# A change to a kernel

A Trainium2 kernel in raw Bass. Each change is traced through the code before it is run; then its result is given, and at the end why.

## The inputs

From the reference program:

~~~python
D_MODEL = 1024
BATCH = 1
SEQ = 512
DEPTH = 2
GRID_W = 64
EPS = 1e-6
A_HEADS = 8
A_KV_HEADS = 2
A_HEAD_DIM = 64
A_GROUP = A_HEADS // A_KV_HEADS
A_BLOCK = 128
ROPE_THETA = 10000.0
ROPE_FREQS = A_HEAD_DIM // 4
DN_HEADS = 8
DN_DK = 64
DN_DV = 64
DN_CONV_W = 5
DN_CHUNK = 64
D_FF = 2816
FFN_CONV_W = 3
N_BRANCH = 2
A_Q = A_HEADS * A_HEAD_DIM
A_KV = A_KV_HEADS * A_HEAD_DIM
DN_QK = DN_HEADS * DN_DK
DN_V = DN_HEADS * DN_DV
SPLIT_SIZES = (A_Q, A_KV, A_KV, DN_QK, DN_QK, DN_V, 2 * DN_HEADS, 2 * DN_HEADS, DN_V, N_BRANCH * D_MODEL)
N_IN = A_Q + 2 * A_KV + 2 * DN_QK + 2 * DN_V + 4 * DN_HEADS + N_BRANCH * D_MODEL
N_MEM = 256
HEAD_DIM = 128
RET_HEADS = D_MODEL // (2 * HEAD_DIM)
RET_DK = HEAD_DIM
RET_DV = HEAD_DIM
RET_CHUNK = 128
ROPE_BASE = 10000.0
HG_HEADS = D_MODEL // (2 * HEAD_DIM)
HG_DK = HEAD_DIM
HG_DV = HEAD_DIM
HG_CHUNK = 64
F_FLOOR = 1e-6
DSA_HEADS = D_MODEL // HEAD_DIM
DSA_HD = HEAD_DIM
DSA_BRANCHES = ((128, 1), (512, 4), (2048, 16))
def setup_inputs(seed=0):
    out = dict(first_inputs(seed))
    for name, value in second_inputs(seed + 1).items():
        if name != "x":
            out[name + "_2"] = value
    return out
def setup_inputs(seed=0):
    import zlib
    import numpy as np
    out = dict(_drawn_inputs(seed))
    spreads = {}
    factors = {'q_norm_g': 8.0,
     'k_norm_g': 8.0,
     'ev_ret_norm_g_2': 7.442,
     'ev_hg_norm_g_2': 7.356,
     'od_q_norm_g_2': 8.0,
     'od_k_norm_g_2': 8.0,
     'xa_norm_g_2': 8.0,
     'xa_mem_norm_g_2': 8.0,
     'xa_q_norm_g_2': 8.0,
     'xa_k_norm_g_2': 8.0,
     'ffn_conv_b_2': 8.0}
    for name, (base, spread) in spreads.items():
        noise = np.random.default_rng([zlib.crc32(name.encode()), seed]).standard_normal(out[name].shape)
        drawn = base * np.exp(spread * noise) if base else spread * noise
        out[name] = jnp.asarray(drawn.astype(out[name].dtype))
    for name, factor in factors.items():
        out[name] = (out[name] * factor).astype(out[name].dtype)
    return out
~~~

## The kernel

This version passes the check below. Parts that the changes do not touch are left out, as marked.

~~~python
from contextlib import ExitStack, contextmanager
import numpy as np
import concourse.bass as bass
from concourse import mybir
P = 128
D_MODEL, SEQ, DEPTH = 1024, 512, 2
KB = D_MODEL // P
NCH = SEQ // P
EPS = 1e-6
A_HEADS, A_KV, A_HD = 8, 2, 64
DN_HEADS, DN_D, DN_CONV_W = 8, 64, 5
D_FF = 2816
# ... lines 13 to 43 left out
def build(nc, w_k8, w_k12, w_k10, xT, memT, par, cst, even, odd, outT, scratch, stop=None, dump=None):
    F, R = mybir.dt.float32, mybir.dt.float32r
    ALU, ACT, AX = mybir.AluOpType, mybir.ActivationFunctionType, mybir.AxisListType
    MUL, ADD, SUB = ALU.mult, ALU.add, ALU.subtract
    ctx = ExitStack()
    with ctx:
        def sb(name, shape, dtype=F):
# ... lines 51 to 54 left out
        def sem(name):
            return ctx.enter_context(nc.semaphore(name))
        X = sb("X", [P, KB * SEQ])
        H_LO, = views(("H_LO", KB * SEQ))
        H = sb("H", [P, KB * SEQ])
        W_LO = views(*((f"W_LO{s}", SLAB_TILES * P) for s in range(SLOTS)))
        SLAB = [sb(f"SLAB{s}", [P, SLAB_TILES * P]) for s in range(SLOTS)]
        ACT_HI, ACT_LO, H_LO2, H_HI = views(("ACT_HI", 12 * SEQ), ("ACT_LO", 12 * SEQ), ("H_LO2", KB * SEQ),
                                            ("H_HI", KB * SEQ))
        ARENA = sb("ARENA", [P, 40 * SEQ])
        CONST = sb("CONST", [P, CST_N])
        PARAM = sb("PARAM", [P, PAR_N])
        SQ = sb("SQ", [P, 2 * SEQ])
        RT = sb("RT", [P, 2 * SEQ])
        QF, KF, VF = sb("QF", [P, SEQ]), sb("KF", [P, SEQ]), sb("VF", [P, SEQ])
        KTOK, VTOK = sb("KTOK", [P, SEQ]), sb("VTOK", [P, SEQ])
        W_HI = views(*((f"W_HI{s}", SLAB_TILES * P) for s in range(SLOTS)))
        WORK = sb("WORK", [P, 7168])
        GROW = sb("GROW", [16, SEQ])
        GTOK = sb("GTOK", [P, NCH * 48])
        COLS = sb("COLS", [P, 5 * 64])
        PC = sb("PC", [P, 5 * 16])
        STAT = sb("STAT", [P, 64])
        PSUM = ctx.enter_context(nc.psum_tensor("PSUM", [P, 8 * SEQ], F))
        BANK = [PSUM[:, b * SEQ:(b + 1) * SEQ] for b in range(8)]
        def A(i, n=SEQ):
            return ARENA[:, bass.ds(i * SEQ, n)]
        def blk(t, i, n=SEQ, w=SEQ):
            return t[:, bass.ds(i * w, n)]
        def C(name, j=0, n=None):
            a, w = CST[name]
            return CONST[:, a + j * P:a + j * P + (n or P)]
        def eps_col(m):
            return CONST[:, CST["eps"][0] + EPS_MULT.index(m):CST["eps"][0] + EPS_MULT.index(m) + 1]
        def G(name, j=0, w=1):
            return PARAM[:, bass.ds(j * 1 + PAR[name][0], w)]
        def tiles(ap, n):
            return ap.rearrange("p (n c) -> p n c", n=n)
        def spread(ap, n):
            return ap.unsqueeze(2).broadcast_to([ap.shape[0], ap.shape[1], n])
        def each(ap, n):
            return ap.unsqueeze(1).broadcast_to([ap.shape[0], n, ap.shape[1]])
        mm = nc.tensor.matmul
        par_in, x_in, mem_in, even_in, odd_in = (sem(n) for n in ("par_in", "x_in", "mem_in", "even_in", "odd_in"))
        slab_in = [sem(f"slab_in{s}") for s in range(SLOTS)]
        slab_split = [sem(f"slab_split{s}") for s in range(SLOTS)]
        h_hi, h_split = sem("h_hi"), sem("h_split")
        bank_full = [sem(f"bank_full{b}") for b in range(4)]
        bank_free = [sem(f"bank_free{b}") for b in range(4)]
        h_ready, out_done = sem("h_ready"), sem("out_done")
        sq_done, ss_done, rt_done = sem("sq_done"), sem("ss_done"), sem("rt_done")
        dve_step, act_step, pool_step = sem("dve_step"), sem("act_step"), sem("pool_step")
        tap_done, conv_done, silu_done, act_ready = (sem(n) for n in ("tap_done", "conv_done", "silu_done", "act_ready"))
        normed, rot_done, qk_ready, v_ready = sem("normed"), sem("rot_done"), sem("qk_ready"), sem("v_ready")
        tok_psum, tok_ready = sem("tok_psum"), sem("tok_ready")
# ... lines 110 to 115 stand in the diff
            "xt_psum", "tt", "ks", "r", "vn", "vz", "su", "s", "o", "oback", "osum", "y", "zero", "kd")}
        ev = {n: sem("ev_" + n) for n in (
            "lb", "lbe", "sc", "scm", "kv", "state", "o", "osum", "mean", "cen", "y", "f", "lnf", "cum", "diff", "e", "qk",
            "kl", "kd", "cumx", "xi")}
        od = {n: sem("od_" + n) for n in ("row", "row_psum", "rowc", "rows_out", "band_in", "band_used")}
        block = ctx.enter_context(nc.Block())
        class Need:
            def __init__(self):
                self.seen, self.turn, self.per = {}, None, {}
            def __call__(self, s, n=1):
                k = s.name
                self.seen[k] = self.seen.get(k, 0) + n
                if self.turn is None:
                    return self.seen[k]
                if k not in self.per:
                    raise AssertionError(f"{k} is not counted in this loop")
                return self.turn * self.per[k] + self.seen[k]
            skip = __call__
            @contextmanager
            def loop(self, eng, count, per):
                self.per = {s.name: n for s, n in per.items()}
                start = {k: self.seen.get(k, 0) for k in self.per}
                with eng.Fori(0, count) as i:
                    self.turn = i
                    yield i
                    self.turn = None
                moved = {k: self.seen.get(k, 0) - start[k] for k in self.per}
                assert moved == self.per, (moved, self.per)
                for k, n in self.per.items():
                    self.seen[k] = start[k] + n * count
                self.per = {}
        taken = {}
        def banks_taken(eng, need, stage):
            for b in range(4):
                eng.wait_ge(bank_free[b], taken[stage][b])
                need.seen[bank_free[b].name] = taken[stage][b]
        need_sp, need_pe, need_act, need_dve, need_pool = (Need() for _ in range(5))
        slot_free = [None] * SLOTS
        def gemm_sp(sp, src, first, slabs, width, halves=False):
            turns, rest = slabs // SLOTS, slabs % SLOTS
            bank = [2 * (s % 2) + 1 if halves else s for s in range(SLOTS)]
            per = 2 if halves else 1
            before = [need_sp.seen.get(bank_full[bank[s]].name, 0) + (s // 2 if halves else 0) for s in range(SLOTS)]
            def load(s, i):
                sp.dma_start(SLAB[s][:, 0:width * P],
                             src[bass.ds(i * SLOTS + (first + s), 1)].rearrange("o p n -> (o p) n")).then_inc(slab_in[s], 16)
            for s in range(SLOTS):
                if slot_free[s] is not None:
                    sp.wait_ge(*slot_free[s])
                load(s, 0)
            with sp.Fori(1, turns) as i:
                for s in range(SLOTS):
                    sp.wait_ge(bank_full[bank[s]], i * per + (before[s] + 1 - per))
                    load(s, i)
            for s in range(rest):
                sp.wait_ge(bank_full[bank[s]], before[s] + turns)
                load(s, turns)
            for s in range(SLOTS):
                slot_free[s] = (bank_full[bank[s]], before[s] + 1 + (turns - 1 + (s < rest)) * per)
            for b in range(4):
                need_sp.skip(bank_full[b], turns * per + (b < rest))
        def split_weights(pool, slabs, width=KB):
            need = need_pool
            def turn(count):
                for s in range(count):
                    raw, hi, lo = (t[s][:, 0:width * P] for t in (SLAB, W_HI, W_LO))
                    value = pool.to_reg(need(slab_in[s], 16))
                    apart(pool)
                    pool.wait_ge(slab_in[s], value)
                    nc.gpsimd.tensor_scalar(hi, raw, 1.0, 0.0, MUL, ADD).then_inc(pool_step, 1)
                    pool.wait_ge(pool_step, need(pool_step))
                    nc.gpsimd.tensor_tensor(lo, raw, hi.bitcast(F), SUB).then_inc(slab_split[s], 1)
            with need.loop(pool, slabs // SLOTS, {slab_in[s]: 16 for s in range(SLOTS)} | {pool_step: SLOTS}):
                turn(SLOTS)
            turn(slabs % SLOTS)
        def whole_slabs(slabs):
            for s in range(SLOTS):
                need_pool.skip(slab_in[s], 16 * (slabs // SLOTS))
        def gemm_pe(pe, slabs, rhs, kb=KB, n=SEQ, halves=False, ready=None, after=None):
            need = need_pe
            exact = isinstance(rhs, tuple)
            base = need.seen.get(ready.name, 0) if ready is not None else 0
            def turn(count, after=None):
                for s in range(count):
                    if exact:
                        pe.wait_ge(slab_split[s], need(slab_split[s]))
                        need.skip(slab_in[s], 16)
                    else:
                        pe.wait_ge(slab_in[s], need(slab_in[s], 16))
                    b = 2 * (s % 2)
                    for b, k0, k1 in ((b, 0, kb // 2), (b + 1, kb // 2, kb)) if halves else ((s, 0, kb),):
                        pe.wait_ge(bank_free[b], need(bank_free[b]))
                        out = BANK[b][:, 0:n]
                        for k in range(k0, k1):
                            w, w_hi, w_lo = (t[s][:, k * P:(k + 1) * P] for t in (SLAB, W_HI, W_LO))
                            if s == 0 and ready is not None:
                                pe.wait_ge(ready, base + k + 1)
                            if exact:
                                mm(out, w_hi, rhs[0](k), start=k == k0, stop=False)
                                mm(out, w_hi, rhs[1](k), start=False, stop=False)
                                last = mm(out, w_lo, rhs[0](k), start=False, stop=k == k1 - 1)
                            else:
                                last = mm(out, w, rhs(k), start=k == k0, stop=k == k1 - 1)
                        last.then_inc(bank_full[b], 1)
                    if after is not None:
                        after(s)
            per = {bank_free[b]: 2 if halves else 1 for b in range(4)} | {slab_in[s]: 16 for s in range(SLOTS)} | \
                ({slab_split[s]: 1 for s in range(SLOTS)} if exact else {})
            whole = slabs // SLOTS - (after is not None)
            if whole == 1:
                turn(SLOTS)
            elif whole:
                with need.loop(pe, whole, per):
                    turn(SLOTS)
            turn(SLOTS if after is not None else slabs % SLOTS, after)
            if ready is not None:
                need.skip(ready, kb)
# ... lines 233 to 236 left out
        def h_block(k):
            return blk(H, k)
# ... lines 239 to 244 left out
        def skip_banks(need, turns, banks=(0, 1, 2, 3), n=1):
            for b in banks:
                need.skip(bank_full[b], turns * n)
        def copy_out_act(act, turns, first, func=ACT.Copy, n=SEQ, last=4):
            need = need_act
            with need.loop(act, turns, {bank_full[b]: 1 for b in range(4)}) as i:
                for b in range(4):
                    value = act.to_reg(need(bank_full[b]))
                    apart(act)
                    act.wait_ge(bank_full[b], value)
                    nc.scalar.activation(A(i * 4 + (first + b), n), BANK[b][:, 0:n], func
                                         ).then_inc(bank_free[b], 1)
        def add_to_x_dve(dve, turns=range(KB // 4)):
            need = need_dve
            for i in turns:
                for b in range(4):
                    dve.wait_ge(bank_full[b], need(bank_full[b]))
                    xb = blk(X, i * 4 + b)
# ... lines 263 to 281 left out
        def squares_late(k):
            return A(12 + k)
        def h_hi_act(k, hi=H_HI):
            nc.scalar.activation(blk(hi, k), blk(H, k), ACT.Copy).then_inc(h_hi, 1)
# ... lines 286 to 297 left out
        def h_lo_dve(dve, k, lo, hi=H_HI):
            dve.wait_ge(h_hi, need_dve(h_hi))
            nc.vector.tensor_tensor(blk(lo, k), blk(H, k), blk(hi, k).bitcast(F), SUB).then_inc(h_split, 1)
# ... lines 301 to 316 left out
        def norms_act(act, *specs):
            need = need_act
            for c in specs:
                n = c["n"]
                def turn(i, count):
                    for s in range(count):
                        for j in range(c["per"]):
                            last = nc.scalar.activation(SQS[s][:, j * n:(j + 1) * n],
                                                        A(i * (2 * c["per"]) + (c["first"] + s * c["per"] + j), n), ACT.Square)
# ... lines 326 to 353 left out
        def norms_dve(dve, *specs):
            need = need_dve
            for c in specs:
                n = c["n"]
                def turn(i, count):
                    for s in range(count):
# ... lines 360 to 363 left out
                        for j in range(c["per"]):
                            x = A(i * (2 * c["per"]) + (c["first"] + s * c["per"] + j), n)
# ... lines 366 to 412 left out
        def attend_act(act, jobs, biased=False):
# ... lines 414 to 422 left out
            for t, job in enumerate(jobs):
# ... lines 424 to 426 left out
                nc.scalar.activation(PROBT[t % 2][:, 0:job["keys"]], TURNED[t % 2][:, 0:job["keys"]], ACT.Copy
# ... lines 428 to 468 left out
        def conv_act(act):
            need = need_act
            def silu(i, b):
# ... lines 472 to 474 left out
                nc.scalar.activation(A(i * 4 + (6 + b)), A(i * 4 + (6 + b)), ACT.Silu).then_inc(bank_free[b], 1)
            per = {bank_full[b]: 1 for b in range(4)} | {conv_done: 4}
            with need.loop(act, 3, per) as i:
                for b in range(4):
                    value = act.to_reg(need(bank_full[b]))
                    apart(act)
                    act.wait_ge(bank_full[b], value)
                    nc.scalar.activation(A(i * 4 + (6 + b)), BANK[b][:], ACT.Identity,
# ... lines 483 to 486 left out
        def conv_dve(dve):
# ... lines 488 to 500 left out
            skip_banks(need, 5)
            skip_banks(need, 1, (0, 1, 2))
        conv_name = [None]
        def w_in_pe(pe):
            split_pe_h()
            gemm_pe(pe, W_IN_SLABS, h_parts(H_LO2), ready=h_split)
# ... lines 507 to 511 left out
        def tail_act(act):
            for b, to in enumerate((4, 5, 22)):
                act.wait_ge(bank_full[b], need_act(bank_full[b]))
                nc.scalar.activation(A(to), BANK[b][:], ACT.Copy).then_inc(bank_free[b], 1)
# ... lines 516 to 532 left out
        def grid_act(act):
# ... lines 534 to 536 left out
            nc.scalar.activation(VTOK[:], BANK[2][:], ACT.Copy).then_inc(tok_ready, 1)
            norms_act(act, *grid_norms(delta_l[0]))
            norms_done(act)
            with need.loop(act, 4, attend_counts(GRID_JOBS)[1]) as b:
                attend_act(act, GRID_JOBS)
                nc.scalar.activation(A(b), BANK[7][:], ACT.Copy).then_inc(oc_done, 1)
        def grid_pe(pe):
# ... lines 544 to 550 left out
            rope_pe(pe, A(4))
# ... lines 552 to 554 left out
            with need.loop(pe, 4, per) as b:
                rope_pe(pe, A(b))
                pe.wait_ge(qk_ready, need(qk_ready))
                attend_pe(pe, GRID_JOBS)
        def grid_dve(dve, l):
# ... lines 560 to 562 left out
            rope_dve(dve, A(4), KF)
            c = attend_counts(GRID_JOBS)[2]
            with need.loop(dve, 4, c | {rot_done: 1, dve_step: c[dve_step] + 2}) as b:
                rope_dve(dve, A(b), QF)
# ... lines 567 to 600 left out
        def delta_prep_act(act):
# ... lines 602 to 612 left out
            nc.scalar.activation(tiles(GTOK[:], NCH), tiles(BANK[4], NCH)[:, :, 0:48], ACT.Copy).then_inc(dn["gtok"], 1)
            act.wait_ge(dn["cum_psum"], need(dn["cum_psum"]))
            nc.scalar.activation(cols64(CUM), BANK[5][:, 0:64], ACT.Copy)
# ... lines 616 to 618 left out
            nc.scalar.activation(GROW[:], BANK[6][0:16, :], ACT.Copy).then_inc(dn["grow"], 1)
# ... lines 620 to 639 left out
        def delta_prep_dve(dve, l):
# ... lines 641 to 650 left out
            nc.vector.tensor_tensor(cols64(E_REST), BANK[5][:, 64:128], cols64(CUM), SUB).then_inc(dn["cols"], 1)
# ... lines 652 to 665 left out
        def delta_act(act):
# ... lines 667 to 671 left out
            with need.loop(act, DN_HEADS // 2, per) as p:
                nc.scalar.activation(KF[:], A(p + 10), ACT.Copy)
                nc.scalar.activation(QF[:], A(p + 6), ACT.Copy).then_inc(qk_ready, 1)
                act.wait_ge(tok_psum, need(tok_psum))
                nc.scalar.activation(KTOK[:], BANK[4][:], ACT.Copy)
                nc.scalar.activation(VTOK[:], BANK[5][:], ACT.Copy).then_inc(tok_ready, 1)
# ... lines 678 to 683 left out
                for level in range(NL):
                    if level:
                        for d in range(2):
                            act.wait_ge(dn["x_psum"], need(dn["x_psum"]))
                            nc.scalar.activation(XS[d], pair2(BA[d]), ACT.Copy).then_inc(dn["x"], 1)
                    if level < NL - 1:
                        for d in range(2):
                            act.wait_ge(dn["tr_psum"], need(dn["tr_psum"]))
                            nc.scalar.activation(TM[d], pair2(BA[d]), ACT.Copy).then_inc(dn["t"], 1)
                for step in range(NCH):
                    for d in range(2):
                        n = step if d == 0 else NCH - 1 - step
                        act.wait_ge(dn["vn"], need(dn["vn"]))
                        for hh in range(2):
                            last = nc.scalar.activation(VNZ[d][:, hh * 192:hh * 192 + 64],
                                                        BANK[BA[d] + 1][:, hh * 64:hh * 64 + 64], ACT.Copy,
# ... lines 700 to 702 left out
                nc.scalar.activation(SQ[:, SEQ:], BANK[3][:], ACT.Copy).then_inc(dn["oback"], 1)
# ... lines 704 to 797 left out
        def delta_dve(dve, l):
# ... lines 799 to 802 left out
            with need.loop(dve, DN_HEADS // 2, per) as p:
# ... lines 804 to 812 left out
                for d in range(2):
                    dve.wait_ge(dn["gb"], need(dn["gb"]))
                    nc.vector.tensor_tensor(four(XS[d]), four(pair2(BA[d])), pc8_by_head(CUM, d), SUB).then_inc(dve_step, 1)
# ... lines 816 to 818 left out
                for d in range(2):
# ... lines 820 to 826 left out
                    nc.vector.tensor_tensor(tiles(TT[d], 8), each(C("ident"), 8), tiles(CT[d], 8), SUB
# ... lines 828 to 834 left out
                for level in range(1, NL):
                    for d in range(2):
                        dve.wait_ge(dn["xt_psum"], need(dn["xt_psum"]))
                        nc.vector.tensor_tensor(TT[d], TT[d], pair2(BB[d]), SUB).then_inc(dn["tt"], 1)
# ... lines 839 to 841 left out
                        dve.wait_ge(dn["ks"], need(dn["ks"]))
                        for hh in range(2):
                            c0, c1 = hh * 64, hh * 64 + 64
                            last = nc.vector.scalar_tensor_tensor(RR[d][:, c0:c1], BANK[BA[d]][:, c0:c1], pcol(NEG_EG, d, n, hh),
                                                                  VTOK[:, n * P + c0:n * P + c1], MUL, ADD)
                        last.then_inc(dn["r"], 1)
                    for d, n in enumerate(order):
                        dve.wait_ge(dn["su"], need(dn["su"]))
                        if step:
                            dve.wait_ge(dn["s"], need(dn["s"], 1))
                        for hh in range(2):
                            h0, h1 = hh * 64, hh * 64 + 64
                            last = nc.vector.scalar_tensor_tensor(ST[d][h0:h1, h0:h1], ST[d][h0:h1, h0:h1],
                                                                  pcol(E_TOT, d, n, hh, h0, h1), BANK[d][h0:h1, h0:h1], MUL, ADD)
                        last.then_inc(dn["s"], 1)
                need.skip(dn["s"], 2)
                dve.wait_ge(dn["oback"], need(dn["oback"]))
                nc.vector.tensor_tensor(QF[:], BANK[2][:], SQ[:, SEQ:], ADD).then_inc(dn["osum"], 1)
                dve.wait_ge(rt_done, need(rt_done))
                nc.vector.reciprocal(RT[:, 0:SEQ], RT[:, 0:SEQ]).then_inc(dve_step, 1)
                dve.wait_ge(dve_step, need(dve_step))
                nc.vector.scalar_tensor_tensor(KF[:], QF[:], G(f"dn_g{l}"), RT[:, 0:SEQ], MUL, MUL).then_inc(dve_step, 1)
                dve.wait_ge(dve_step, need(dve_step))
                nc.vector.tensor_tensor(A(p + 6), KF[:], A(p + 18), MUL).then_inc(dn["y"], 1)
        def delta_pool(pool):
            need = need_pool
            per = {dn["pc"]: 1, tok_ready: 1, dn["decay"]: 2, dn["lvl1"]: 2, dn["x_psum"]: 2 * (NL - 1), dn["y"]: 1}
            with need.loop(pool, DN_HEADS // 2, per) as p:
                nc.gpsimd.tensor_copy(VF[:], A(p + 14)).then_inc(v_ready, 1)
                nc.gpsimd.memset(WORK[:, 6912:7168], 0.0).then_inc(dn["zero"], 1)
                pool.wait_ge(dn["pc"], need(dn["pc"]))
                for d in range(2):
                    pool.wait_ge(dn["decay"], need(dn["decay"]))
                    nc.gpsimd.tensor_tensor(tiles(QKD[d], 8), tiles(XS[d], 8), each(C(INCL[d]), 8), MUL
                                            ).then_inc(dn["scaled"], 1)
                pool.wait_ge(tok_ready, need(tok_ready))
                for d in range(2):
                    last = nc.gpsimd.tensor_tensor(KD[d].rearrange("p (n h c) -> p n h c", n=NCH, h=2),
                                                   KTOK[:].rearrange("p (n h c) -> p n h c", n=NCH, h=2),
                                                   pc8(E_REST, d).unsqueeze(3).broadcast_to([P, NCH, 2, 64]), MUL)
                last.then_inc(dn["kd"], 1)
                for level in range(1, NL):
                    for d in range(2):
                        if level == 1:
                            pool.wait_ge(dn["lvl1"], need(dn["lvl1"]))
                        else:
                            pool.wait_ge(dn["x_psum"], need(dn["x_psum"]))
                        nc.gpsimd.tensor_tensor(tiles(CT[d], 8), tiles(AT[d], 8), each(C(LEV[d], level), 8), MUL
                                                ).then_inc(dn["ct"], 1)
                need.skip(dn["x_psum"], 2)
                pool.wait_ge(dn["y"], need(dn["y"]))
        def gates_pe(pe):
            need = need_pe
# ... lines 895 to 906 stand in the diff
                act.wait_ge(mixed_ready, need_act(mixed_ready))
                h_hi_act(k)
            skip_banks(need_act, 2)
        def gates_dve(dve, l):
# ... lines 911 to 917 stand in the diff
                for nb in range(4):
                    ya, yd = 2 * (nb % 2), 2 * (nb % 2) + 1
                    dve.wait_ge(bank_full[ya], need(bank_full[ya]))
                    nc.vector.tensor_tensor(QF[:], BANK[ya][:], A(i * 4 + (10 + nb)), MUL
                                            ).then_inc(bank_free[ya], 1)
                    dve.wait_ge(bank_full[yd], need(bank_full[yd]))
                    nc.vector.tensor_tensor(KF[:], BANK[yd][:], A(i * 4 + (18 + nb)), MUL
                                            ).then_inc(bank_free[yd], 1)
                    dve.wait_ge(bank_free[ya], need(bank_free[ya]))
                    dve.wait_ge(bank_free[yd], need(bank_free[yd]))
                    nc.vector.tensor_tensor(blk(H, i * 4 + nb), QF[:], KF[:], ADD).then_inc(mixed_ready, 1)
                    dve.wait_ge(mixed_ready, need(mixed_ready))
            for k in range(KB):
                h_lo_dve(dve, k, H_LO)
            add_to_x_dve(dve)
        GT, UP = [QF, KF], [VF, KTOK]
        def ffn_pe(pe, stage, last=False):
            split_pe_h()
            taken[f"up{stage}"] = [need_pe.seen[bank_free[b].name] + 1 for b in range(4)]
            for part, blocks in enumerate(FFN_PARTS):
                gemm_pe(pe, 2 * blocks, h_parts(H_LO), ready=None if part else h_split)
                gemm_pe(pe, KB, (rhs_of(ACT_HI), rhs_of(ACT_LO)), kb=blocks, ready=act_ready,
                        after=rms_between(pe, h_block) if part and not last else None)
            taken[f"ffn{stage}"] = [need_pe.seen[bank_free[b].name] + 1 for b in range(4)]
        def ffn_act(act, stage, conv, bias):
            need = need_act
            both = bias is None
            banks_taken(act, need, f"up{stage}")
            per = {bank_full[b]: 1 for b in range(4)} | {bank_free[b]: 1 for b in range(4)} | {act_ready: 2}
            first = 0
            for blocks in FFN_PARTS:
                with need.loop(act, blocks // 2, per) as i:
                    for s in range(2):
                        g, v = 2 * s, 2 * s + 1
                        value = act.to_reg(need(bank_full[g]))
                        apart(act)
                        act.wait_ge(bank_full[g], value)
                        if both:
                            nc.scalar.activation(GT[s][:], BANK[g][:], ACT.Identity, scale=G(conv, (i * 2 + (first + s)) * 6 + 1)
                                                 ).then_inc(tap_done, 1)
                            value = act.to_reg(need(bank_full[v]))
                            apart(act)
                            act.wait_ge(bank_full[v], value)
                            nc.scalar.activation(UP[s][:], BANK[v][:], ACT.Identity, scale=G(conv, (i * 2 + (first + s)) * 6 + 4)
                                                 ).then_inc(tap_done, 1)
                        else:
                            need.skip(bank_full[v])
                            nc.scalar.activation(GT[s][:], BANK[g][:], ACT.Identity, scale=G(conv, (i * 2 + (first + s)) * 3 + 2),
                                                 bias=G(bias, i * 2 + (first + s))).then_inc(tap_done, 1)
                        act.wait_ge(bank_free[g], need(bank_free[g]))
                        nc.scalar.activation(GT[s][:], GT[s][:], ACT.Silu if both else ACT.Gelu_apprx_tanh).then_inc(silu_done, 1)
                        need.skip(bank_free[v])
                        act.wait_ge(act_ready, need(act_ready))
                first += blocks
                skip_banks(need, KB // 4)
                for b in range(4):
                    need.skip(bank_free[b], KB // 4)
        def ffn_dve(dve, stage, conv, bias):
# ... lines 976 to 979 left out
            per = {tap_done: 4 if both else 2, dve_step: 8 if both else 4, silu_done: 2, bank_free[1]: 1, bank_free[3]: 1} | \
                ({} if both else {bank_full[1]: 1, bank_full[3]: 1, act_ready: 2})
            first = 0
            for blocks in FFN_PARTS:
                with need.loop(dve, blocks // 2, per) as i:
                    for s in range(2):
# ... lines 986 to 1003 left out
                        else:
                            dve.wait_ge(bank_full[v], need(bank_full[v]))
                            nc.vector.tensor_tensor(UP[s][:], GT[s][:], BANK[v][:], MUL).then_inc(bank_free[v], 1)
                            dve.wait_ge(bank_free[v], need(bank_free[v]))
                        hi, lo = blk(ACT_HI, i * 2 + s), blk(ACT_LO, i * 2 + s)
                        nc.vector.tensor_copy(hi, UP[s][:]).then_inc(dve_step, 1)
                        dve.wait_ge(dve_step, need(dve_step))
                        nc.vector.tensor_tensor(lo, UP[s][:], hi.bitcast(F), SUB).then_inc(act_ready, 1)
# ... lines 1012 to 1014 left out
                skip_banks(need, blocks // 2, (0, 1, 2, 3) if both else (0, 2))
# ... lines 1016 to 1034 left out
        def ret_act(act):
# ... lines 1036 to 1039 left out
            with need.loop(act, EV_HEADS, per) as h:
# ... lines 1041 to 1043 left out
                nc.scalar.activation(KTOK[:], BANK[4][:], ACT.Copy, scale=CONST[:, bass.ds(h + CST["zeta"][0], 1)])
                nc.scalar.activation(VTOK[:], BANK[5][:], ACT.Copy).then_inc(tok_ready, 1)
                act.wait_ge(ev["o"], need(ev["o"]))
                nc.scalar.activation(QF[:], BANK[2][:], ACT.Copy).then_inc(ev["osum"], 1)
# ... lines 1048 to 1051 left out
        def ret_pe(pe):
# ... lines 1053 to 1056 left out
            with need.loop(pe, EV_HEADS, per) as h:
                mm(BANK[0][:], C("rot_perm"), A(h), start=True, stop=True)
                mm(BANK[1][:], C("rot_perm"), A(h + 4), start=True, stop=True).then_inc(rot_done, 1)
# ... lines 1060 to 1086 left out
        def ret_dve(dve):
# ... lines 1088 to 1091 left out
            with need.loop(dve, EV_HEADS, per) as h:
                nc.vector.tensor_tensor(QF[:], A(h), E_("cosr", 0, SEQ), MUL)
                nc.vector.tensor_tensor(KF[:], A(h + 4), E_("cosr", 0, SEQ), MUL).then_inc(dve_step, 1)
# ... lines 1095 to 1108 left out
                nc.vector.tensor_tensor(KF[:], QF[:], BANK[3][:], SUB).then_inc(ev["cen"], 1)
# ... lines 1110 to 1114 left out
                nc.vector.tensor_tensor(blk(H, h), KF[:], A(h + 20), MUL).then_inc(ev["y"], 1)
                dve.wait_ge(ev["y"], need(ev["y"]))
        def ret_pool(pool):
            need = need_pool
            banks_taken(pool, need, "even")
            with need.loop(pool, EV_HEADS, {ev["y"]: 1}) as h:
                nc.gpsimd.tensor_copy(VF[:], A(h + 8)).then_inc(v_ready, 1)
                pool.wait_ge(ev["y"], need(ev["y"]))
        LB, OML = STAT[:, 16:20], STAT[:, 20:24]
        def bound_dve(dve):
# ... lines 1125 to 1132 left out
            for j in range(3):
                last = nc.vector.tensor_tensor(ex_[j], raw[j], mx, SUB)
# ... lines 1135 to 1157 left out
        def hgrn_act(act):
            need = need_act
            per = {ev["f"]: 1, ev["diff"]: NLV + 1, ev["kl"]: NLV, ev["cumx"]: 1, tok_psum: 1, ev["o"]: 1, ss_done: 1}
            with need.loop(act, EV_HEADS, per):
# ... lines 1162 to 1172 left out
                nc.scalar.activation(KTOK[:], BANK[6][:], ACT.Copy)
                nc.scalar.activation(VTOK[:], BANK[7][:], ACT.Copy).then_inc(tok_ready, 1)
                act.wait_ge(ev["o"], need(ev["o"]))
                nc.scalar.activation(VF[:], BANK[2][:], ACT.Copy)
# ... lines 1177 to 1214 left out
        def halves(t, b):
# ... lines 1216 to 1218 left out
        def hgrn_dve(dve):
# ... lines 1220 to 1223 left out
            with need.loop(dve, EV_HEADS, per) as h:
                nc.vector.tensor_scalar(SQ[:, 0:SEQ], A(h + 28), STAT[:, bass.ds(h + 20, 1)], STAT[:, bass.ds(h + 16, 1)],
# ... lines 1226 to 1236 left out
                def diff(level):
                    if level <= NLV:
                        lo, hi, edge = halves(CUMF, LEVELS[level - 1])
                        dlo, dhi, _ = halves(DIFF[(level - 1) % 2], LEVELS[level - 1])
                        nc.vector.tensor_tensor(dlo, edge, lo, SUB)
                        nc.vector.tensor_tensor(dhi, hi, edge, SUB).then_inc(ev["diff"], 1)
                    else:
                        end = tiles(CUMF, NCH)[:, :, P - 1:P].broadcast_to([P, NCH, P])
                        nc.vector.tensor_tensor(tiles(DIFF[NLV % 2], NCH), end, tiles(CUMF, NCH), SUB).then_inc(ev["diff"], 1)
# ... lines 1246 to 1273 left out
                nc.vector.tensor_tensor(blk(H, h + 4), KF[:], A(h + 24), MUL).then_inc(ev["y"], 1)
                dve.wait_ge(ev["y"], need(ev["y"]))
        def hgrn_pool(pool):
            need = need_pool
            need.skip(ev["sc"], EV_HEADS)
            with need.loop(pool, EV_HEADS, {ev["e"]: NLV + 1, ev["sc"]: NLV + 1, ev["y"]: 1, ev["f"]: 1}) as h:
                nc.gpsimd.tensor_copy(QF[:], A(h + 12)).then_inc(v_ready, 1)
                nc.gpsimd.tensor_copy(VF[:], A(h + 16)).then_inc(v_ready, 1)
# ... lines 1282 to 1317 left out
        def rows_act(act):
            need = need_act
            with need.loop(act, OD_HEADS, {od["row_psum"]: 1, od["rows_out"]: 16}) as h:
                act.wait_ge(od["row_psum"], need(od["row_psum"]))
                nc.scalar.activation(ROWC, PSUM[:, 4 * SEQ:4 * SEQ + TOEP_W], ACT.Copy).then_inc(od["rowc"], 1)
# ... lines 1323 to 1327 left out
        def dsa_pool(pool):
# ... lines 1329 to 1331 left out
            with need.loop(pool, OD_HEADS, {tok_ready: 1, od["band_used"]: 1}) as h:
                band = scratch[bass.ds(h, 1), P - 1:P - 1 + P * (TOEP_W - 1)].rearrange("o (p c) -> (o p) c", c=TOEP_W - 1)
                pool.dma_start(BAND, band[:, 0:SEQ]).then_inc(od["band_in"], 16)
                nc.gpsimd.tensor_copy(VF[:], A(h + 16)).then_inc(v_ready, 1)
                pool.wait_ge(tok_ready, need(tok_ready))
                pool.wait_ge(od["band_used"], need(od["band_used"]))
        def dsa_act(act):
# ... lines 1339 to 1343 left out
            with need.loop(act, OD_HEADS, per) as h:
                nc.scalar.activation(QF[:], A(h), ACT.Copy).then_inc(qk_ready, 1)
                act.wait_ge(tok_psum, need(tok_psum))
                nc.scalar.activation(VTOK[:], BANK[2][:], ACT.Copy).then_inc(tok_ready, 1)
                attend_act(act, OD_JOBS, True)
                nc.scalar.activation(blk(H, h), BANK[7][:], ACT.Copy).then_inc(h_ready, 1)
# ... lines 1350 to 1361 left out
        def dsa_dve(dve):
# ... lines 1363 to 1365 left out
            with need.loop(dve, OD_HEADS, attend_counts(OD_JOBS, True)[2] | {od["band_in"]: 16, od["band_used"]: 1}) as h:
                nc.vector.tensor_copy(KF[:], A(h + 8)).then_inc(qk_ready, 1)
# ... lines 1368 to 1381 left out
        def xa_act(act, l):
            need = need_act
            copy_out_act(act, 2, 8, n=N_MEM)
            rms_act(act, X, h_block, SEQ, f"mixed{l}", H_LO2)
# ... lines 1386 to 1391 left out
            with need.loop(act, XA_HEADS, per) as h:
                nc.scalar.activation(Q2[:], A(h * 2, 2 * SEQ), ACT.Copy).then_inc(qk_ready, 1)
                act.wait_ge(tok_psum, need(tok_psum))
                nc.scalar.activation(VTOK[:], BANK[2][:], ACT.Copy).then_inc(tok_ready, 1)
                attend_act(act, XA_JOBS)
                nc.scalar.activation(blk(H, h * 2), BANK[7][:], ACT.Copy).then_inc(h_ready, 1)
                nc.scalar.activation(blk(H, h * 2 + 1), BANK[3][:], ACT.Copy).then_inc(h_ready, 1)
            need.skip(h_ready, KB)
            act.wait_ge(h_ready, h_written[f"xa{l}"])
            for k in range(KB):
                h_hi_act(k, ACT_HI)
            skip_banks(need, 2)
# ... lines 1404 to 1406 left out
        def out_pe(pe):
            gemm_pe(pe, 4, h_parts(H_LO, ACT_HI), ready=h_split)
            rms_pe(pe, mem_square, N_MEM)
            need_pe.seen[h_split.name] -= KB
            gemm_pe(pe, 4, h_parts(H_LO, ACT_HI), ready=h_split)
        def out_act(act, l):
# ... lines 1413 to 1416 left out
            for k in range(KB):
                h_hi_act(k, ACT_HI)
            act.wait_ge(mem_in, 16 * (l + 1))
            rms_act(act, MEM, mem_square, N_MEM)
        def out_dve(dve, l):
            for k in range(KB):
                h_lo_dve(dve, k, H_LO, ACT_HI)
# ... lines 1424 to 1426 left out
        def xa_pe(pe, l):
            need = need_pe
            need_pe_h(pe)
            gemm_pe(pe, 8, rhs_of(MEMH, N_MEM), n=N_MEM)
            rms_pe(pe, h_block)
            gemm_pe(pe, 8, rhs_of(MEMH, N_MEM), n=N_MEM)
            split_pe_h()
            gemm_pe(pe, 8, h_parts(H_LO, H_LO2), ready=h_split)
# ... lines 1435 to 1448 left out
            gemm_pe(pe, 8, h_parts(H_LO, ACT_HI), ready=h_split, after=rms_between(pe, squares_late))
            taken[f"xa_done{l}"] = [need.seen[bank_free[b].name] + 1 for b in range(4)]
        def xa_dve(dve, l):
            need = need_dve
            skip_banks(need, 4)
            rms_dve(dve, X, H, SEQ, f"xa_g{l}", H_LO, H_LO2)
            skip_banks(need, 2)
            banks_taken(dve, need, f"xa{l}")
            norms_dve(dve, *xa_norms(l))
            with need.loop(dve, XA_HEADS, attend_counts(XA_JOBS)[2]) as h:
                for j in range(2):
                    last = nc.vector.tensor_copy(K2[:, j * N_MEM:(j + 1) * N_MEM], A(h * 2 + (8 + j), N_MEM))
                last.then_inc(qk_ready, 1)
                attend_dve(dve, XA_JOBS)
            for k in range(KB):
                h_lo_dve(dve, k, H_LO, ACT_HI)
            add_to_x_dve(dve)
        def xa_pool(pool, l):
            need = need_pool
            banks_taken(pool, need, f"xa{l}")
            with need.loop(pool, XA_HEADS, {tok_ready: 1}) as h:
                nc.gpsimd.tensor_copy(VF[:, 0:N_MEM], A(h * 2 + 16, N_MEM))
                nc.gpsimd.tensor_copy(VF[:, N_MEM:], A(h * 2 + 17, N_MEM)).then_inc(v_ready, 1)
                pool.wait_ge(tok_ready, need(tok_ready))
        def out_xa_pool(pool, l):
            split_weights(pool, KB)
            whole_slabs(2 * KB)
            split_weights(pool, KB)
            xa_pool(pool, l)
            pool.wait_ge(h_ready, h_written[f"xa{l}"])
            split_weights(pool, KB)
        def ffn_pool(pool):
            for blocks in FFN_PARTS:
                split_weights(pool, 2 * blocks)
                split_weights(pool, KB, blocks)
        @block.tensor
        def _(pe):
# ... lines 1486 to 1497 left out
            for l in range(DEPTH):
                split_pe_h()
                if l == 0:
                    gemm_pe(pe, 32, h_parts(H_LO), ready=h_split)
                    ret_pe(pe)
                    hgrn_pe(pe)
                else:
                    gemm_pe(pe, 24, h_parts(H_LO), ready=h_split)
# ... lines 1506 to 1514 left out
        def _(act):
# ... lines 1516 to 1530 left out
            for l in range(DEPTH):
                rms_act(act, X, h_block, SEQ, "ffn20" if l else "ffn11", H_HI)
                if l == 0:
                    copy_out_act(act, 5, 0)
                    copy_out_act(act, 2, 20, ACT.Silu)
                    copy_out_act(act, 1, 28, ACT.Sigmoid)
                    ret_act(act)
                    bound_act(act)
                    hgrn_act(act)
                else:
                    copy_out_act(act, 6, 0)
                    rows_act(act)
                    dsa_act(act)
                out_act(act, l)
                skip_banks(need_act, 2)
                xa_act(act, l)
                rms_act(act, X, squares_late, SEQ, f"xa_done{l}", H_HI)
                ffn_act(act, f"2{l}", f"gconv{l}", f"gbias{l}")
        @block.vector
        def _(dve):
            for b in range(4):
                nc.vector.memset(STAT[:, 60 + b:61 + b], 0.0).then_inc(bank_free[b], 1)
            for s in range(2):
                nc.vector.memset(STAT[:, 58 + s:59 + s], 0.0).then_inc(normed, 1)
            need_dve.skip(normed, 2)
            dve.wait_ge(par_in, need_dve(par_in, 32))
            for l in range(DEPTH):
                rms_dve(dve, X, H, SEQ, f"mix_g{l}", H_LO2)
                conv_name[0] = f"conv{l}"
                conv_dve(dve)
                grid_dve(dve, l)
                delta_prep_dve(dve, l)
                delta_dve(dve, l)
                gates_dve(dve, l)
                rms_dve(dve, X, H, SEQ, f"ffn_g{l}", H_LO)
                ffn_dve(dve, f"1{l}", f"fconv{l}", None)
            for l in range(DEPTH):
                rms_dve(dve, X, H, SEQ, f"mix2_g{l}", H_LO)
                if l == 0:
                    skip_banks(need_dve, 8)
                    ret_dve(dve)
                    bound_dve(dve)
                    hgrn_dve(dve)
                else:
                    skip_banks(need_dve, 6)
                    rows_dve(dve)
                    dsa_dve(dve)
                out_dve(dve, l)
                xa_dve(dve, l)
                rms_dve(dve, X, H, SEQ, f"ffn2_g{l}", H_LO)
                ffn_dve(dve, f"2{l}", f"gconv{l}", f"gbias{l}")
        @block.gpsimd
        def _(pool):
            need = need_pool
            pool.wait_ge(par_in, need_pool(par_in, 32))
            for l in range(DEPTH):
                split_weights(pool, W_IN_SLABS)
# ... lines 1588 to 1596 stand in the diff
                pool.dma_start(ARENA[:, 36 * SEQ:36 * SEQ + n], src).then_inc(done, 16)
                pool.dma_start(MEM.rearrange("p (k n) -> p k n", k=KB), memT.rearrange("(k p) n -> p k n", p=P)
                               ).then_inc(mem_in, 16)
            split_weights(pool, 32)
            tables("even", even, EVEN_N, even_in)
            ret_pool(pool)
            hgrn_pool(pool)
            need.skip(tok_ready, 2 * EV_HEADS)
            out_xa_pool(pool, 0)
            ffn_pool(pool)
            split_weights(pool, 24)
            tables("odd", odd, ODD_N, odd_in)
            dsa_pool(pool)
            pool.wait_ge(h_ready, h_written["mixer1"])
            out_xa_pool(pool, 1)
            ffn_pool(pool)
        @block.sync
        def _(sp):
            sp.dma_start(X[:].rearrange("p (k n) -> p k n", k=KB), xT.rearrange("(k p) n -> p k n", p=P)).then_inc(x_in, 16)
            sp.dma_start(CONST[:], cst).then_inc(par_in, 16)
            sp.dma_start(PARAM[:], par).then_inc(par_in, 16)
            at = at_down = 0
            layers = [((W_IN_SLABS, False), (16, False), (KB, True), (KB, False))] * 2 + [((n + 5 * KB, False),) for n in (32, 24)]
            for products in layers:
                for slabs, halves in products:
                    gemm_sp(sp, w_k8, at, slabs, KB, halves)
                    at += slabs
                for blocks, w_down in zip(FFN_PARTS, (w_k12, w_k10)):
                    gemm_sp(sp, w_k8, at, 2 * blocks, KB)
                    at += 2 * blocks
                    gemm_sp(sp, w_down, at_down, KB, blocks)
                at_down += KB
            for b in range(4):
                sp.wait_ge(bank_free[b], taken["ffn21"][b])
            sp.dma_start(outT.rearrange("(k p) n -> p k n", p=P), X[:].rearrange("p (k n) -> p k n", k=KB)).then_inc(out_done, 16)
            sp.wait_ge(out_done, 16)
def tiles_of(w, columns_):
    k = w.shape[0]
    blocks = w.reshape(k // P, P, w.shape[1] // P, P).transpose(2, 0, 1, 3)
    return blocks[columns_]
def slabs_of(t, width):
    t = t.reshape(-1, width, P, P)
    return np.ascontiguousarray(t.transpose(0, 2, 1, 3)).reshape(t.shape[0], P, width * P)
def by_channel(v):
    return v.reshape(-1, P).T
def constants():
    f = np.float32
    i = np.arange(P)
    out = {"ident": np.eye(P), "ones": np.ones((P, P)), "mean": np.full((P, P), 1.0 / P)}
    out["half"] = (i[:, None] // 64 == i[None, :] // 64)
    grid = np.zeros((P, P))
    for m in range(P):
        first = (m // 16) % 2 == 0
# ... lines 1650 to 1771 left out
~~~

## The check

Each version is built for the chip and then run in the instruction-level simulator with its race detector on. The run must end, and the outputs must be finite and agree with the reference within bounds. A version can fail by a data race, a semaphore race, a deadlock, NaN or inf, wrong values, a read of memory that it has not written, or a refusal by the build. The simulator fills memory that was never written with NaN and refuses most reads of bytes that still belong to an earlier tile.

## Change 1, to the kernel above

~~~diff
--- before.py
+++ after.py
@@ -110,6 +110,7 @@
         s_done, max_done, p_done, pn_done, pt_done, ptc_done, o_done, oc_done = (
             sem(n) for n in ("s_done", "max_done", "p_done", "pn_done", "pt_done", "ptc_done", "o_done", "oc_done"))
         mixed_ready = sem("mixed_ready")
+        y_hi, y_split = sem("y_hi"), sem("y_split")
         dn = {n: sem("dn_" + n) for n in (
             "logit", "exps", "gates", "gtok_psum", "gtok", "cum_psum", "cum_exp", "cols", "grow_psum", "grow",
             "pc", "masks", "kk", "at", "qd", "gb", "arg", "decay", "scaled", "gp", "gpe", "ct", "lvl1", "tr_psum", "t", "x_psum", "x",
@@ -895,12 +896,18 @@
             pe.wait_ge(dn["y"], need(dn["y"], 4))
             gemm_pe(pe, 16, h_parts(H_LO), ready=h_split)
             taken[f"gates{delta_l[0]}"] = [need.seen[bank_free[b].name] + 1 for b in range(4)]
-            gemm_pe(pe, 8, lambda k: A(k) if k < 4 else A(6 + k - 4), halves=True)
+            gemm_pe(pe, 8, (branch_hi, lambda k: blk(H_LO, k)), halves=True, ready=y_split)
             gemm_pe(pe, 8, h_parts(H_LO), ready=h_split, after=rms_between(pe, squares_late))
             taken[f"out{delta_l[0]}"] = [need.seen[bank_free[b].name] + 1 for b in range(4)]
+        def branch(k):
+            return A(k) if k < 4 else A(6 + k - 4)
+        def branch_hi(k):
+            return blk(H_LO2, 2 + k) if k < 6 else blk(ACT_HI, k - 2)
         def gates_act(act):
             for k in range(KB):
                 h_hi_act(k)
+            for k in range(KB):
+                nc.scalar.activation(branch_hi(k), branch(k), ACT.Copy).then_inc(y_hi, 1)
             copy_out_act(act, 4, 10, ACT.Sigmoid)
             skip_banks(need_act, 2, n=2)
             for k in range(KB):
@@ -911,7 +918,12 @@
             need = need_dve
             for k in range(KB):
                 h_lo_dve(dve, k, H_LO)
-            skip_banks(need, 4)
+            skip_banks(need, 3)
+            for b in range(4):
+                dve.wait_ge(bank_full[b], need(bank_full[b]))
+            for k in range(KB):
+                dve.wait_ge(y_hi, need(y_hi))
+                nc.vector.tensor_tensor(blk(H_LO, k), branch(k), branch_hi(k).bitcast(F), SUB).then_inc(y_split, 1)
             banks_taken(dve, need, f"gates{l}")
             per = {bank_full[b]: 2 for b in range(4)} | {bank_free[b]: 2 for b in range(4)} | {mixed_ready: 4}
             with need.loop(dve, 2, per) as i:
@@ -1588,9 +1600,7 @@
                 delta_l[0] = l
                 delta_pool_start(pool)
                 delta_pool(pool)
-                split_weights(pool, 16)
-                whole_slabs(KB)
-                split_weights(pool, KB)
+                split_weights(pool, 16 + 2 * KB)
                 ffn_pool(pool)
             def tables(stage, src, n, done):
                 banks_taken(pool, need, stage)
~~~

### Trace

1. The diff, hunk by hunk.
   - Semaphores `y_hi` and `y_split` are added.
   - `gates_pe`: the halved 8-slab product changes its right operand from raw `A(k)` to the pair `(branch_hi, H_LO)`, with `ready=y_split`.
   - `branch` and `branch_hi` are new; the latter names H_LO2 blocks 2..7 and ACT_HI blocks 4, 5.
   - `gates_act`: eight rounding copies into `branch_hi`, each incrementing `y_hi`.
   - `gates_dve`: three turns of banks are skipped instead of four, the fourth is waited for, then eight subtractions write H_LO and increment `y_split`.
   - Pool: one split of 32 slabs replaces 16 split, 8 passed over, 8 split.

2. Pool counts. The old form moved `slab_in[s]` by 16·4 + 16·2 + 16·2 = 128 per slot. The new form runs 32/4 = 8 turns of 16, also 128. `slab_split[s]` rises 8 times. PE consumes 4 (16 slabs), 2 (halved 8) and 2 (last 8, one plain turn and one with `after`), which is 8. The counts agree.

3. Builder's loop check in `gemm_pe`. `exact` is true because `rhs` is a tuple. With `halves`, slots 0 and 2 use banks 0, 1 and slots 1 and 3 use banks 2, 3. So `bank_free` moves 2 each, `slab_in` 16 by `skip`, `slab_split` 1. `per` holds exactly these. `y_split` is waited for as `base + k + 1`, outside `need`, so the missing key raises nothing. Layer 0 has base 0 and waits 1..8; `need.skip(ready, kb)` makes layer 1 base 8, waits 9..16. DVE increments 8 per layer.

4. Can Pool overwrite W_HI[s] while PE reads it? The split for the next turn waits for `slab_in[s]`. SP issues that load only after `bank_full[2*(s%2)+1]`, the slot's second half: for turn 1, slot 0 at before + 1, slot 2 one higher. That increment sits on PE's last matmul of the slot, so the slot's reads are over.

5. Where do the views lie? The body of `views` is left out (lines 51 to 54), so placement has to come from printed use. ACT_HI, ACT_LO, H_LO2 and H_HI are 12 + 12 + 8 + 8 = 40 blocks, exactly `ARENA`, which is declared next. Separate storage would need X 16, H_LO 16, H 16, W_LO 24, SLAB 24, views 80 and ARENA 80 KiB, already 256 KiB; the Trainium skill gives 224 KiB per partition with about 208 usable. So views share bytes with the tensor declared after them: H_LO with H, W_LO with SLAB, the four with ARENA, W_HI with WORK. Uses agree: `lo = raw - hi` is safe in place, and W_in takes its low part in H_LO2, leaving H for the gates. The out product, which reads H_LO, has its squares sent to `squares_late` (A(12+k)) and not to H.

6. New ARENA writes under that layout. H_LO2 blocks 2..7 are A(26)..A(31); ACT_HI blocks 4, 5 are A(4), A(5). `copy_out_act(act, 4, 10, ...)` fills A(10)..A(25); H_HI is A(32)..A(39); `branch` is A(0..3) and A(6..9). These do not meet. A(4), A(5) held the grid keys and values, used before the delta stage.

7. Is A(6)..A(9) complete when ACT reads it? DVE writes `A(p + 6)` and increments `dn["y"]`. The end of the ACT loop is left out. Its first line rewrites `KF[:]`, which DVE reads just before `y`, and no wait stands between the loop head and that line. A passing kernel therefore must hold ACT until DVE's use of KF is over, at the tail of each trip, the last included. The exact wait is unseen; nothing printed contradicts it.

8. DVE's first write of H_LO. Is PE still reading the gate product's low parts there? `skip_banks(need, 3)` followed by `need(bank_full[b])` for four banks waits for the fourth turn of 16 slabs. Each increment is on a matmul, and the Trainium skill's TensorE page has matmuls start and complete in program order. So those reads have ended, and the write is closed by `dve.wait_ge(bank_full[b], need(bank_full[b]))`. The `y_hi` wait covers the operand `branch_hi(k)`.

9. How long must H_LO then survive? The halved product reads `blk(H_LO, k)` as `rhs[1](k)` for every slab: slab 0 reads blocks 0..3 into bank 0 and 4..7 into bank 1; slab 1 reads all eight again into banks 2 and 3; so on to slab 7. The loop in `gates_dve` meanwhile ends each output with `nc.vector.tensor_tensor(blk(H, i * 4 + nb), QF[:], KF[:], ADD)`. H block j is H_LO block j.

10. First trip by hand, i = 0, nb = 0. DVE waits for `bank_full[0]` and `bank_full[1]` of slab 0, forms QF and KF, waits for its own `bank_free` increments and writes H(0). At that moment PE is free to be in slab 1: its banks 2 and 3 were released earlier, and its only other wait is `slab_split[1]`. Slab 1 reads H_LO(0) at k = 0 into bank 2. Does anything order the two? `y_split` is already at 8 and never re-tested against this write; `mixed_ready` is waited for by ACT and DVE, and PE's product does not take it. Nothing does.

11. Middle and last trips. At nb = 3, H(3) is written after slab 3, while slabs 4..7 of the second turn still read H_LO(3). At i = 1, nb = 2, H(6) is written after slab 6 while slab 7 reads H_LO(6) into bank 3. PE's later waits on `bank_free[0]` and `[1]` are met by the QF and KF multiplies, issued before the H write, so they do not cover it either. Before the change the right operand was `A(k)`, and H was free here.

12. Consequence for values: where the write lands first, `w_hi · H_LO(0)` adds a whole mixed activation where a rounding remainder belongs, a large error. That is finite, but the unordered access comes first and holds under any timing.

13. Remaining places. ACT's `h_hi_act(k)` on mixed blocks writes H_HI, not read by the halved product. The new operands are SBUF, read by ScalarE, VectorE and TensorE, and PSUM use is unchanged.

14. Weighing: counts, slots and the ARENA blocks hold. The fault is H_LO serving as moving operand through slab 7 while DVE refills the same bytes as H from slab 0 on. The race detector is expected to report DVE's write of H against PE's read of H_LO in layer 0. On a chip, wrong values would follow. The remaining doubt is the unseen body of `views`.

Verdict before the run: it fails with a data race (chance of passing: 6 in 100).

### Result

The version failed with a data race.

~~~text
RaceCondition: Single-core race (core 0)
WRITE(H) without proper synchronization with prior op READ(H_LO) which is PE instruction #2800, but this WRITE is only synchronized with PE instructions through #2798.
Prior Instruction I-1187 :  PE Matmult out=[dt.float32@PSUM_set+1024:[[4096, 128], [1, 512]]] in=[dt.float32r@H_LO_set:[[4096, 128], [1, 512]], dt.float32r@W_HI1_set:[[1536, 128], [1, 128]]] start_tensor_calc=False stop_tensor_calc=False tile_size=(128, 128) tile_position=(0, 0) 
Current Instruction I-12223 : DVE TensorTensor out=[dt.float32@H_set:R[DVE_tmp_12228][[4096, 128], [1, 512]]] in=[dt.float32@QF_set:[[512, 128], [1, 512]], dt.float32@KF_set:[[512, 128], [1, 512]]] op=AluOpType.add  update:S[mixed_ready]++1
~~~

## Trying a fix

Step 10 found it: the message's DVE write of `H` from QF and KF, updating `mixed_ready`, meets PE #2800, the slab 1 read (`W_HI1`, PSUM+1024 is bank 2) of `H_LO`; DVE is synchronized only through #2798. The low parts need bytes outside `H`; their spent raw blocks serve.

~~~diff
--- before.py
+++ after.py
@@ -897,9 +897,11 @@
             gemm_pe(pe, 16, h_parts(H_LO), ready=h_split)
             taken[f"gates{delta_l[0]}"] = [need.seen[bank_free[b].name] + 1 for b in range(4)]
-            gemm_pe(pe, 8, (branch_hi, lambda k: blk(H_LO, k)), halves=True, ready=y_split)
+            gemm_pe(pe, 8, (branch_hi, branch_lo), halves=True, ready=y_split)
             gemm_pe(pe, 8, h_parts(H_LO), ready=h_split, after=rms_between(pe, squares_late))
             taken[f"out{delta_l[0]}"] = [need.seen[bank_free[b].name] + 1 for b in range(4)]
         def branch(k):
             return A(k) if k < 4 else A(6 + k - 4)
+        def branch_lo(k):
+            return blk(ACT_HI, k if k < 4 else 2 + k)
         def branch_hi(k):
             return blk(H_LO2, 2 + k) if k < 6 else blk(ACT_HI, k - 2)
@@ -924,5 +926,5 @@
             for k in range(KB):
                 dve.wait_ge(y_hi, need(y_hi))
-                nc.vector.tensor_tensor(blk(H_LO, k), branch(k), branch_hi(k).bitcast(F), SUB).then_inc(y_split, 1)
+                nc.vector.tensor_tensor(branch_lo(k), branch(k), branch_hi(k).bitcast(F), SUB).then_inc(y_split, 1)
             banks_taken(dve, need, f"gates{l}")
             per = {bank_full[b]: 2 for b in range(4)} | {bank_free[b]: 2 for b in range(4)} | {mixed_ready: 4}
~~~

ACT_HI blocks 0..3 and 6..9 likely are A(0..3) and A(6..9), so each remainder replaces its raw block after `y_hi` shows that ACT has read it. No mixed write touches those bytes, and `branch_hi` keeps ACT_HI 4 and 5. Counts and space stay unchanged. The risks are the unseen view layout, an unseen reader of the raw blocks, and a later fault that the first one hid. Chance of passing: 88 in 100.

The patched version passed the check.

The run confirms that with `branch_lo` the check reports neither this race nor a later one; the patched version was not run on a chip. The patch cures the fault and keeps the split product whole. It gives up the raw blocks and leaves `gates_dve`'s four `bank_full` waits, which guarded the `H_LO` write and which the new target likely does not need. The placement of ACT_HI over A(0..11) is inferred; a pass does not settle it.

## Why change 1 failed

The rule that decides the case is the check's: a write by one engine needs synchronization with every earlier read of its bytes by another engine. Before the change the halved product's operand was raw `A(k)`, so PE read no bytes of `H` while the loop in `gates_dve` filled it; ACT reads each block there only after `mixed_ready`. Likely the same holds again with `branch_lo` over those raw blocks.

A chip would be harmed. Slab 4 waits for a `bank_free[0]` that DVE raises after H(0) is written, so by the code it always multiplies a mixed activation in place of a remainder.

The trace in hindsight. Steps 9 and 10 decided it: the remainder is read through slab 7, and the first H write waits only for slab 0.

One sentence of step 11 is too broad. The `bank_free[0]` and `[1]` waits that the multiplies of one output satisfy do come before that output's H write. Slab 4's wait on `bank_free[0]`, however, is met by the multiply of nb = 2, which DVE issues after H(0) is written, so slab 4 is ordered behind that write and reads the wrong bytes. Step 12's condition on timing therefore falls away for slab 4.

Recounted: 128 per slot on Pool, 8 for `y_split` per layer, 256 KiB in step 5, and A(26) to A(31) in step 6 all hold. Step 5 inferred the layout because the body of `views` is left out; the message settles the H and H_LO pair only. Step 7 rests on unseen lines at the end of the ACT loop; the patched version reads the same raw blocks and passes.

The wait of step 8 was right for a write to H_LO.

To carry over. When a matmul operand is moved into a buffer that shares bytes with another name, find the last slab that reads it and check that every later write to those bytes under the other name is ordered after that slab's reads, not only after the matmuls of the bank it drains.
